# A change to a kernel

A Trainium2 kernel in Tile. Each change is traced through the code before it is run; then its result is given, and at the end why.

## The inputs

From the reference program:

~~~python
D_MODEL = 1024
BATCH = 1
SEQ = 256
DEPTH = 2
N_A_LAYERS = DEPTH // 2
N_B_LAYERS = DEPTH - N_A_LAYERS
EPS = 1e-6
D_RNN = D_MODEL
RG_HEADS = 4
RG_BLOCK = D_RNN // RG_HEADS
CONV_W = 4
RG_C = 8.0
HEAD_DIM = 128
N_HEADS = D_MODEL // HEAD_DIM
D_ATT = N_HEADS * HEAD_DIM
MOBA_BLOCK = 256
MOBA_TOPK = 3
Q_CHUNK = 16
NEG_INF = -1e30
kernel_name = 'hawk_moba_yoco_hybrid'
_drawn_inputs = setup_inputs
def setup_inputs(seed: int = 0) -> dict:
    key = jax.random.key(seed)
    ks = jax.random.split(key, 24)
    f32 = jnp.float32
    def nrm(k, shape, scale):
        return scale * jax.random.normal(k, shape, f32)
    a0 = jax.random.uniform(ks[12], (N_A_LAYERS, D_RNN), f32, 0.9, 0.999)
    s0 = a0 ** (1.0 / RG_C)
    return {
        'x': nrm(ks[0], (BATCH, SEQ, D_MODEL), 1.0),
        'c': nrm(ks[1], (BATCH, D_MODEL), 1.0),
        'mod_w': nrm(ks[2], (DEPTH, D_MODEL, 3 * D_MODEL), 0.5 * D_MODEL ** -0.5),
        'mod_b': nrm(ks[3], (DEPTH, 3 * D_MODEL), 0.02),
        'norm_g': 1.0 + nrm(ks[4], (DEPTH, D_MODEL), 0.02),
        'rg_w_in': nrm(ks[5], (N_A_LAYERS, D_MODEL, 2 * D_RNN), D_MODEL ** -0.5),
        'rg_conv_w': nrm(ks[6], (N_A_LAYERS, CONV_W, D_RNN), CONV_W ** -0.5),
        'rg_conv_b': nrm(ks[7], (N_A_LAYERS, D_RNN), 0.01),
        'rg_w_a': nrm(ks[8], (N_A_LAYERS, RG_HEADS, RG_BLOCK, RG_BLOCK), RG_BLOCK ** -0.5),
        'rg_b_a': nrm(ks[9], (N_A_LAYERS, D_RNN), 0.01),
        'rg_w_x': nrm(ks[10], (N_A_LAYERS, RG_HEADS, RG_BLOCK, RG_BLOCK), RG_BLOCK ** -0.5),
        'rg_b_x': nrm(ks[11], (N_A_LAYERS, D_RNN), 0.01),
        'rg_lambda': jnp.log(s0) - jnp.log1p(-s0),
        'rg_w_out': nrm(ks[13], (N_A_LAYERS, D_RNN, D_MODEL), D_RNN ** -0.5),
        'kv_norm_g': 1.0 + nrm(ks[14], (D_MODEL,), 0.02),
        'kv_mod_w': nrm(ks[15], (D_MODEL, 2 * D_MODEL), 0.5 * D_MODEL ** -0.5),
        'kv_mod_b': nrm(ks[16], (2 * D_MODEL,), 0.02),
        'w_kv': nrm(ks[17], (D_MODEL, 2 * D_ATT), D_MODEL ** -0.5),
        'att_w_in': nrm(ks[18], (N_B_LAYERS, D_MODEL, 2 * D_ATT), D_MODEL ** -0.5),
        'att_w_out': nrm(ks[19], (N_B_LAYERS, D_ATT, D_MODEL), D_ATT ** -0.5),
        'final_norm_g': 1.0 + nrm(ks[20], (D_MODEL,), 0.02),
    }
def setup_inputs(seed=0):
    import zlib
    import numpy as np
    out = dict(_drawn_inputs(seed))
    spreads = {}
    factors = {'norm_g': 8.0,
     'rg_conv_b': 7.406,
     'rg_b_a': 8.0,
     'rg_b_x': 8.0,
     'kv_norm_g': 8.0,
     'kv_mod_b': 8.0,
     'final_norm_g': 2.957}
    for name, (base, spread) in spreads.items():
        noise = np.random.default_rng([zlib.crc32(name.encode()), seed]).standard_normal(out[name].shape)
        drawn = base * np.exp(spread * noise) if base else spread * noise
        out[name] = jnp.asarray(drawn.astype(out[name].dtype))
    for name, factor in factors.items():
        out[name] = (out[name] * factor).astype(out[name].dtype)
    return out
~~~

## The kernel

This version passes the check below.

~~~python
import math
from contextlib import ExitStack
import concourse.bass as bass
import concourse.tile as tile
from concourse import mybir
from concourse.masks import make_identity
from concourse._compat import with_exitstack
F32 = mybir.dt.float32
F32R = mybir.dt.float32r
BF16 = mybir.dt.bfloat16
I32 = mybir.dt.int32
AF = mybir.ActivationFunctionType
ALU = mybir.AluOpType
AX = mybir.AxisListType
P = 128
D = 1024
KT = D // P
S = 256
ST = S // P
NH = 8
EPS = 1e-6
NEG = -1e30
NRAW = 11
NSPL = 3
NAHEAD = 2
NWARM = 30
MOD_ON_PE = {"m0", "mk", "g0"}
@with_exitstack
def kernel_body(ctx: ExitStack, tc: tile.TileContext, x, c, mod_w, mod_b, norm_g,
                       rg_w_in, rg_conv_w, rg_conv_b, rg_w_a, rg_b_a, rg_w_x, rg_b_x,
                       rg_lambda, rg_w_out, kv_norm_g, kv_mod_w, kv_mod_b, w_kv,
                       att_w_in, att_w_out, final_norm_g, out):
    nc = tc.nc
    V, A, PE, G = nc.vector, nc.scalar, nc.tensor, nc.gpsimd
    const = ctx.enter_context(tc.tile_pool(name="const", bufs=1))
    act = ctx.enter_context(tc.tile_pool(name="act", bufs=1))
    small = ctx.enter_context(tc.tile_pool(name="small", bufs=2))
    tmp = ctx.enter_context(tc.tile_pool(name="tmp", bufs=2))
    rawp = ctx.enter_context(tc.tile_pool(name="rawp", bufs=NRAW))
    splp = ctx.enter_context(tc.tile_pool(name="splp", bufs=NSPL))
    accp = ctx.enter_context(tc.tile_pool(name="accp", bufs=6, space=bass.MemoryType.PSUM))
    psp = ctx.enter_context(tc.tile_pool(name="psp", bufs=2, space=bass.MemoryType.PSUM))
    x, c, out = x[0], c[0], out[0]
    w_in, w_out = rg_w_in[0], rg_w_out[0]
    aw_in, aw_out = att_w_in[0], att_w_out[0]
    def rows(w, kt0, n):
        return w[kt0 * P:(kt0 + n) * P, :].rearrange("(k p) n -> p k n", p=P)
    def cols(w, c0, n):
        return w[:, c0:c0 + n].rearrange("(k p) n -> p k n", p=P)
    loads = []
    def want(name, shape, *src):
        loads.append((name, shape, src))
    def want_cols(nm, w, c0):
        for q in range(2):
            want(f"{nm}_{q}", [P, 4, 256], cols(w[q * 512:(q + 1) * 512], c0, 256))
    def want_rows(nm, w, k0=0, k1=KT):
        for k in range(k0, k1):
            want(f"{nm}_{k}", [P, D], w[k * P:(k + 1) * P, :])
    def want_pair(nm, w, i):
        want(f"{nm}_{i}", [P, 2, 512], rows(w, 2 * i, 2))
    for i in range(4):
        if i == 0:
            for k in range(2):
                want(f"m0h0_{k}", [P, KT, P], cols(mod_w[0], k * P, P))
                want(f"m0c0_{k}", [P, KT, P], cols(mod_w[0], D + k * P, P))
                want_rows("wu", w_in[:, 0:D], k, k + 1)
        else:
            want_cols(f"m0h{i}", mod_w[0], i * 256)
            want_cols(f"m0c{i}", mod_w[0], D + i * 256)
            want_rows("wu", w_in[:, 0:D], 2 * i, 2 * i + 2)
        want_pair("wga", w_in[:, D:D + 512], i)
    for j in range(2):
        want_cols(f"wg{2 + j}", w_in, D + (2 + j) * 256)
        for h in (2 * j, 2 * j + 1):
            want(f"wax{h}", [P, 4, 256], rg_w_a[0, h].rearrange("(k p) n -> p k n", p=P),
                 rg_w_x[0, h].rearrange("(k p) n -> p k n", p=P))
    want_rows("g0", mod_w[0][:, 2 * D:])
    for n in range(2):
        for q in range(4):
            want_pair(f"wo{n}", w_out[:, n * 512:(n + 1) * 512], q)
    for i in range(4):
        want_cols(f"mkh{i}", kv_mod_w, i * 256)
        want_cols(f"mkc{i}", kv_mod_w, D + i * 256)
        want_rows("wv", w_kv[:, D:], 2 * i, 2 * i + 2)
        want_pair("wka", w_kv[:, 0:512], i)
    for i in range(2, 4):
        want_cols(f"wk{i}", w_kv, i * 256)
    for i in range(4):
        want_cols(f"m1h{i}", mod_w[1], i * 256)
        want_cols(f"m1c{i}", mod_w[1], D + i * 256)
        want_rows("wgb", aw_in[:, D:], 2 * i, 2 * i + 2)
        want_pair("wqa", aw_in[:, 0:512], i)
    for i in range(2, 4):
        want_cols(f"wq{i}", aw_in, i * 256)
    want_rows("g1", mod_w[1][:, 2 * D:])
    for n in range(2):
        for q in range(4):
            want_pair(f"wo2{n}", aw_out[:, n * 512:(n + 1) * 512], q)
    index = {l[0]: i for i, l in enumerate(loads)}
    weights = [l[0] for l in loads if l[0][0] == "w"]
    windex = {n: i for i, n in enumerate(weights)}
    halves = {}
    got = {}
    def get(name):
        top = min(index[name] + NRAW, len(loads) - 1)
        while len(got) <= top:
            n, shape, src = loads[len(got)]
            t = rawp.tile(shape, F32, tag="raw", name=n)
            for i, sc in enumerate(src):
                nc.sync.dma_start(t if len(src) == 1 else t[:, 2 * i:2 * i + 2], sc)
            got[n] = t
        return got[name]
    def split_into(raw, hi, lo):
        A.copy(hi, raw)
        V.tensor_sub(lo, raw, hi.bitcast(F32))
    def wsplit(name):
        while len(halves) <= min(windex[name] + NAHEAD, len(weights) - 1):
            n = weights[len(halves)]
            t = get(n)
            shape = list(t.shape)
            hi = splp.tile(shape, F32R, tag="whi", name=n + "_hi")
            lo = splp.tile(shape, F32R, tag="wlo", name=n + "_lo")
            split_into(t, hi, lo)
            halves[n] = hi, lo
        return halves[name]
    def bank(name):
        return accp.tile([P, 512], F32, tag="acc", name=name)
    def pbank(name):
        return psp.tile([P, 512], F32, tag="ps", name=name)
    def mm3(o, ah, al, mh, ml, start, stop):
        PE.matmul(o, ah, mh, start=start, stop=False, skip_group_check=True)
        PE.matmul(o, ah, ml, start=False, stop=False, skip_group_check=True)
        PE.matmul(o, al, mh, start=False, stop=stop, skip_group_check=True)
    def gemm_T(banks, wh, wl, hh, hl, kt):
        for m in range(2 * len(banks)):
            gemm_m(banks, m, wh, wl, hh, hl, kt)
    def gemm_m(banks, m, wh, wl, hh, hl, kt):
        sl = slice(m * P, (m + 1) * P)
        mm3(banks[m // 2][:, (m % 2) * S:(m % 2 + 1) * S], wh[:, sl], wl[:, sl], hh[:, kt], hl[:, kt],
            kt == 0 and m % 2 == 0, kt == KT - 1)
    def proj_cols(name, hh, hl):
        b = bank("pj_" + name)
        for q in range(2):
            wh, wl = wsplit(f"{name}_{q}")
            for k in range(4):
                gemm_T([b], wh[:, k], wl[:, k], hh, hl, 4 * q + k)
        return b
    def pair_T(banks, name, hh, hl, i):
        wh, wl = wsplit(f"{name}_{i}")
        for k in range(2):
            gemm_T(banks, wh[:, k], wl[:, k], hh, hl, 2 * i + k)
    c8 = const.tile([KT, P], F32, name="c8")
    nc.sync.dma_start(c8, c.rearrange("(k p) -> k p", p=P))
    xr = act.tile([P, ST, D], F32, tag="xr", name="xr", bufs=2)
    for s in range(ST):
        nc.sync.dma_start(xr[:, s], x[s * P:(s + 1) * P, :])
    ones = const.tile([P, P], F32, name="ones")
    V.memset(ones, 1.0)
    ident = const.tile([P, P], F32, name="ident")
    make_identity(nc, ident)
    wm = pbank("warm")
    def warm(n):
        for _ in range(n):
            PE.matmul(wm[:, 0:P], ones, ones, start=True, stop=True)
    warm(7)
    maskf = const.tile([P, P], F32, name="maskf")
    G.memset(maskf, 0.0)
    G.affine_select(maskf, maskf, pattern=[[-1, P]], compare_op=ALU.is_ge, fill=NEG, base=0, channel_multiplier=1)
    pa = const.tile([64, P], F32, name="pa")
    pb = const.tile([88, P], F32, name="pb")
    G.dma_start(pa[0:48], mod_b.rearrange("l (k p) -> (l k) p", p=P))
    G.dma_start(pa[48:64], norm_g.rearrange("l (k p) -> (l k) p", p=P))
    G.dma_start(pb[0:32], rg_conv_w[0].rearrange("j (k p) -> (j k) p", p=P))
    for i, t in enumerate((rg_conv_b, rg_b_a, rg_b_x, rg_lambda)):
        G.dma_start(pb[32 + 8 * i:40 + 8 * i], t[0].rearrange("(k p) -> k p", p=P))
    G.dma_start(pb[64:72], kv_norm_g.rearrange("(k p) -> k p", p=P))
    G.dma_start(pb[72:88], kv_mod_b.rearrange("(k p) -> k p", p=P))
    sela = const.tile([P, 1], F32, name="sela")
    V.memset(sela, 0.0)
    selb = const.tile([P, 2, P], F32, name="selb")
    V.memset(selb, 0.0)
    for j in range(4):
        V.memset(sela[32 * j:32 * j + 1, :], 1.0)
        V.memset(selb[32 * j:32 * j + 1, j // 2], 1.0)
    pt = pbank("pt_c")
    PE.transpose(pt[:, 0:KT], c8, ident[0:KT, 0:KT])
    cT = const.tile([P, KT], F32, name="cT")
    V.tensor_copy(cT, pt[:, 0:KT])
    th = small.tile([P, KT], F32, name="cth")
    A.activation(th, cT, AF.Tanh, scale=0.5)
    V.scalar_tensor_tensor(th, th, 1.0, cT, ALU.add, ALU.mult)
    csT = const.tile([P, KT], F32, name="csT")
    V.tensor_scalar(csT, th, 0.5, None, ALU.mult)
    csB = const.tile([P, KT, 32], F32, name="csB")
    V.tensor_copy(csB, csT.unsqueeze(2).broadcast_to([P, KT, 32]))
    warm(NWARM)
    def rstd_of(ss, nm):
        n = ss.shape[-1]
        v = small.tile([P, n], F32, tag="rv", name="rv_" + nm)
        V.tensor_scalar(v, ss, 1.0 / D, EPS, ALU.mult, ALU.add)
        y = small.tile([P, n], F32, tag="ry", name="ry_" + nm)
        V.tensor_scalar(y.bitcast(I32), v.bitcast(I32), -0.5, float(0x5f3759df), ALU.mult, ALU.add)
        nv = small.tile([P, n], F32, tag="rn", name="rn_" + nm)
        V.tensor_scalar(nv, v, -0.5, None, ALU.mult)
        t = small.tile([P, n], F32, tag="rt", name="rt_" + nm)
        for _ in range(3):
            V.tensor_mul(t, y, y)
            V.tensor_mul(t, t, nv)
            V.scalar_tensor_tensor(y, t, 1.5, y, ALU.add, ALU.mult)
        return y
    def sumsq(row, ss, nm):
        sq = tmp.tile([P, D], F32, tag="xn", name="sq_" + nm, bufs=2)
        A.activation(sq, row, AF.Square, accum_out=ss)
    def norm_T(row, rstd, xnT, s, nm):
        xn = tmp.tile([P, D], F32, tag="xn", name="xn_" + nm, bufs=2)
        V.tensor_scalar(xn, row, rstd, None, ALU.mult)
        for q in range(2):
            ps = pbank(f"tp_{nm}{q}")
            for k in range(4):
                PE.transpose(ps[:, k * P:(k + 1) * P], xn[:, (4 * q + k) * P:(4 * q + k + 1) * P], ident)
            A.copy(xnT[:, 4 * q:4 * q + 4, s * P:(s + 1) * P], ps.rearrange("p (k n) -> p k n", n=P))
    def mod_part(nm, tag, parts):
        n = parts[0][0][0].shape[-1]
        part = tmp.tile([P, 2 * n], F32, tag="part", name=f"part{tag}")
        if nm in MOD_ON_PE:
            gv = pbank(f"gv{tag}")
            for w in range(2):
                for kt, (t, j) in enumerate(parts[w]):
                    q = kt % 4
                    PE.matmul(gv[32 * q:32 * q + 32, w * n:w * n + n], csB[:, kt, :], t[:, j, :],
                              start=(kt < 4), stop=(kt >= 4), tile_position=(0, 32 * q), skip_group_check=True)
            A.copy(part, gv[:, 0:2 * n])
            return part, sela
        for w in range(2):
            acc = part[:, w * n:w * n + n]
            for kt, (t, j) in enumerate(parts[w]):
                if kt == 0:
                    A.activation(acc, t[:, j], AF.Identity, scale=csT[:, 0:1])
                else:
                    V.scalar_tensor_tensor(acc, t[:, j], csT[:, kt:kt + 1], acc, ALU.mult, ALU.add)
        return part, ones[:, 0:1]
    def mod_h(nm, k0, n, parts, xnT, hi, lo, gain, bias1, bias):
        tag = f"{nm}{k0}"
        part, sv = mod_part(nm, tag, parts)
        cp = pbank(f"mc_{tag}")
        for k in range(2 * n):
            PE.matmul(cp[:, k:k + 1], part[:, k * P:(k + 1) * P], sv, start=True, stop=True, skip_group_check=True)
        sl = slice(k0, k0 + n)
        sh = small.tile([P, 2], F32, tag="sh", name=f"sh{tag}")
        gg = small.tile([P, 2], F32, tag="gg", name=f"gg{tag}")
        V.tensor_add(gg[:, 0:n], cp[:, n:2 * n], bias1[:, sl])
        V.tensor_mul(gg[:, 0:n], gg[:, 0:n], gain[:, sl])
        V.tensor_add(sh[:, 0:n], cp[:, 0:n], bias[:, sl])
        for k in range(n):
            hr = tmp.tile([P, S], F32, tag="hr", name=f"hr{tag}{k}", bufs=4)
            A.activation(hr, xnT[:, k0 + k], AF.Identity, bias=sh[:, k:k + 1], scale=gg[:, k:k + 1])
            split_into(hr, hi[:, k0 + k], lo[:, k0 + k])
    def mod_pair(nm, i, *args):
        parts = [[(get(f"{nm}{w}{i}_{r}"), j) for r in range(2) for j in range(4)] for w in "hc"]
        mod_h(nm, 2 * i, 2, parts, *args)
    def mod_one(nm, i, k, *args):
        parts = [[(get(f"{nm}{w}{i}_{k}"), j) for j in range(KT)] for w in "hc"]
        mod_h(nm, 2 * i + k, 1, parts, *args)
    def mod_gate(nm, src):
        gb = act.tile([P, D], F32, tag="gateB", name="gate_" + nm)
        row = const.tile([1, D], F32, tag="row", name="row_" + nm)
        G.dma_start(row, src)
        G.partition_broadcast(gb, row)
        if nm in MOD_ON_PE:
            gv = pbank("gv" + nm)
            for i in range(4):
                for k in range(2):
                    t = get(f"{nm}_{2 * i + k}")
                    for n in range(2):
                        j = 2 * n + k
                        PE.matmul(gv[32 * j:32 * j + 32, :], csB[:, 2 * i + k, :], t[:, n * 512:(n + 1) * 512],
                                  start=(i == 0), stop=(i == 3), tile_position=(0, 32 * j), skip_group_check=True)
            part = tmp.tile([P, 512], F32, tag="part", name="part" + nm)
            A.copy(part, gv)
            args = [(selb[:, n], part) for n in range(2)]
        else:
            acc = tmp.tile([P, D], F32, tag="rr", name="macc" + nm, bufs=1)
            for kt in range(KT):
                t = get(f"{nm}_{kt}")
                if kt == 0:
                    A.activation(acc, t, AF.Identity, scale=csT[:, 0:1])
                else:
                    V.scalar_tensor_tensor(acc, t, csT[:, kt:kt + 1], acc, ALU.mult, ALU.add)
            args = [(ones, acc[:, n * 512:(n + 1) * 512]) for n in range(2)]
        for n in range(2):
            ps = pbank(f"gt{nm}{n}")
            PE.matmul(ps, *args[n], start=True, stop=True)
            V.tensor_add(gb[:, n * 512:(n + 1) * 512], ps, gb[:, n * 512:(n + 1) * 512])
        return gb
    xnT = act.tile([P, KT, S], F32, tag="xnT", name="xnT0")
    ssx = small.tile([P, ST], F32, name="ssx")
    for s in range(ST):
        sumsq(xr[:, s], ssx[:, s:s + 1], f"a{s}")
    get("m0h0_0")
    rstd = rstd_of(ssx, "a")
    for s in range(ST):
        norm_T(xr[:, s], rstd[:, s:s + 1], xnT, s, f"a{s}")
        warm(3)
    pt = pbank("pt_a")
    PE.transpose(pt[:, 0:64], pa, ident[0:64, 0:64])
    paT = const.tile([P, 64], F32, name="paT")
    V.tensor_copy(paT, pt[:, 0:64])
    modbT = paT[:, 0:48].rearrange("p (l w k) -> p l w k", l=2, w=3)
    normT = paT[:, 48:64].rearrange("p (l k) -> p l k", l=2)
    b1T = const.tile([P, 2, KT], F32, name="b1T")
    V.tensor_scalar(b1T, modbT[:, :, 1, :], 1.0, None, ALU.add)
    h0_h = act.tile([P, KT, S], F32R, tag="hAh", name="h0_hi")
    h0_l = act.tile([P, KT, S], F32R, tag="hAl", name="h0_lo")
    ub = [bank(f"u{i}") for i in range(4)]
    gb = [bank(f"ga{i}") for i in range(2)]
    args0 = (xnT, h0_h, h0_l, normT[:, 0], b1T[:, 0], modbT[:, 0, 0])
    def u_rows(*kts):
        w = [wsplit(f"wu_{kt}") for kt in kts]
        for m in range(KT):
            for kt, (wh, wl) in zip(kts, w):
                gemm_m(ub, m, wh, wl, h0_h, h0_l, kt)
    mod_one("m0", 0, 0, *args0)
    mod_one("m0", 0, 1, *args0)
    u_rows(0)
    mod_pair("m0", 1, *args0)
    u_rows(1)
    pair_T(gb, "wga", h0_h, h0_l, 0)
    pt = pbank("pt_b")
    PE.transpose(pt[:, 0:88], pb, ident[0:88, 0:88])
    pbT = const.tile([P, 88], F32, name="pbT")
    V.tensor_copy(pbT, pt[:, 0:88])
    cwT = pbT[:, 0:32].rearrange("p (j k) -> p j k", j=4)
    cbT = pbT[:, 32:40]
    baT = pbT[:, 40:48]
    hbx = const.tile([P, KT], F32, name="hbx")
    V.tensor_scalar(hbx, pbT[:, 48:56], 0.5, None, ALU.mult)
    lamT = pbT[:, 56:64]
    kvnT = pbT[:, 64:72]
    kvbT = pbT[:, 72:88].rearrange("p (w k) -> p w k", w=2)
    kvb1T = const.tile([P, KT], F32, name="kvb1T")
    V.tensor_scalar(kvb1T, kvbT[:, 1], 1.0, None, ALU.add)
    nl = const.tile([P, KT], F32, name="nl")
    V.tensor_scalar(nl, lamT, -1.0, None, ALU.mult)
    na = const.tile([P, KT], F32, name="na")
    V.tensor_tensor(na, lamT, nl, ALU.min)
    ee = const.tile([P, KT], F32, name="ee")
    A.activation(ee, na, AF.Exp)
    uu = const.tile([P, KT], F32, name="uu")
    V.tensor_scalar(uu, ee, 1.0, None, ALU.add)
    ln = const.tile([P, KT], F32, name="ln")
    A.activation(ln, uu, AF.Ln)
    um = const.tile([P, KT], F32, name="um")
    V.tensor_scalar(um, uu, -1.0, None, ALU.add)
    V.tensor_sub(um, ee, um)
    ur = const.tile([P, KT], F32, name="ur")
    V.reciprocal(ur, uu)
    V.tensor_mul(um, um, ur)
    V.tensor_add(um, um, ln)
    sp = const.tile([P, KT], F32, name="sp")
    V.scalar_tensor_tensor(sp, nl, 0.0, um, ALU.max, ALU.add)
    p4 = const.tile([P, KT], F32, name="p4")
    n8 = const.tile([P, KT], F32, name="n8")
    V.tensor_scalar(p4, sp, 4.0, None, ALU.mult)
    V.tensor_scalar(n8, sp, -8.0, None, ALU.mult)
    for i in range(1, 4):
        if i < 3:
            mod_pair("m0", i + 1, *args0)
        if i < 3:
            u_rows(2 * i)
            u_rows(2 * i + 1)
        else:
            u_rows(6, 7)
        pair_T(gb, "wga", h0_h, h0_l, i)
    last = []
    def table(i):
        if last:
            tc.add_manual_dep(i.ins, last[0].ins.name, mybir.DependencyInfo(
                mybir.DependencyClass.NoSync, mybir.DependencyReason.DATA), reason="function tables")
        last[:] = [i]
    def silu2(b, sgt, i):
        tg = tmp.tile([P, 512], F32, tag="tg", name=f"tg_{b.name}")
        A.activation(tg, b, AF.Tanh, scale=0.5)
        V.scalar_tensor_tensor(sgt[:, 2 * i:2 * i + 2].rearrange("p k s -> p (k s)"), tg, 1.0, b, ALU.add, ALU.mult)
    sg = act.tile([P, KT, S], F32, tag="sg", name="sg0")
    uc = act.tile([P, KT, S], F32, tag="uc", name="uc")
    for i in range(2):
        silu2(gb[i], sg, i)
    def conv(m):
        u = ub[m // 2][:, (m % 2) * S:(m % 2 + 1) * S]
        A.activation(uc[:, m], u, AF.Identity, bias=cbT[:, m:m + 1], scale=cwT[:, 3, m:m + 1])
        for sft in range(1, 4):
            V.scalar_tensor_tensor(uc[:, m, sft:], u[:, 0:S - sft], cwT[:, 3 - sft, m:m + 1], uc[:, m, sft:],
                                   ALU.mult, ALU.add)
    for m in range(KT):
        conv(m)
    y_h = act.tile([P, KT, S], F32R, tag="yh", name="y0_hi")
    y_l = act.tile([P, KT, S], F32R, tag="yl", name="y0_lo")
    wg = act.tile([P, KT, S], F32, tag="xr", name="wgx", bufs=2)
    for j in range(2):
        silu2(proj_cols(f"wg{2 + j}", h0_h, h0_l), sg, 2 + j)
        aq = act.tile([P, 8, S], F32, tag=("vr", "kT")[j], name=f"aq{j}")
        ag, qg = aq[:, 0:4], aq[:, 4:8]
        rr = tmp.tile([P, 4, S], F32, tag="rr", name=f"rr{j}", bufs=1)
        js = slice(4 * j, 4 * j + 4)
        for h in range(2):
            d0 = 4 * j + 2 * h
            uh = tmp.tile([P, 2, S], F32R, tag="uh", name=f"uh{d0}")
            ul = tmp.tile([P, 2, S], F32R, tag="ul", name=f"ul{d0}")
            split_into(uc[:, d0:d0 + 2], uh, ul)
            wh, wl = wsplit(f"wax{2 * j + h}")
            pr = bank(f"pa{d0}")
            px = bank(f"px{d0}")
            for w, b in ((0, pr), (2, px)):
                for k in range(2):
                    for m in range(2):
                        sl = slice(m * P, (m + 1) * P)
                        mm3(b[:, m * S:(m + 1) * S], wh[:, w + k, sl], wl[:, w + k, sl], uh[:, k], ul[:, k],
                            k == 0 and m == 0, k == 1)
            tx = tmp.tile([P, 2, S], F32, tag="tg", name=f"tx{d0}")
            for m in range(2):
                dd = slice(d0 + m, d0 + m + 1)
                table(A.activation(rr[:, 2 * h + m], pr[:, m * S:(m + 1) * S], AF.Sigmoid, bias=baT[:, dd]))
            for m in range(2):
                dd = slice(d0 + m, d0 + m + 1)
                table(A.activation(tx[:, m], px[:, m * S:(m + 1) * S], AF.Tanh, bias=hbx[:, dd], scale=0.5))
            V.scalar_tensor_tensor(wg[:, d0:d0 + 2], tx, 1.0, uc[:, d0:d0 + 2], ALU.add, ALU.mult)
        for m in range(4):
            dd = slice(4 * j + m, 4 * j + m + 1)
            table(A.activation(ag[:, m], rr[:, m], AF.Exp, scale=n8[:, dd]))
            table(A.activation(rr[:, m], rr[:, m], AF.Tanh, scale=p4[:, dd]))
        table(A.activation(qg, rr, AF.Sqrt, scale=0.0625))
        V.scalar_tensor_tensor(wg[:, js], ag, 1.0, wg[:, js], ALU.add, ALU.mult)
        V.tensor_mul(wg[:, js], qg, wg[:, js])
        for m in range(4):
            V.tensor_tensor_scan(qg[:, m], ag[:, m], wg[:, 4 * j + m], 0.0, ALU.mult, ALU.add)
        for i in (2 * j, 2 * j + 1):
            sl = slice(2 * i, 2 * i + 2)
            V.tensor_mul(sg[:, sl], qg[:, 2 * i - 4 * j:2 * i - 4 * j + 2], sg[:, sl])
            split_into(sg[:, sl], y_h[:, sl], y_l[:, sl])
    def out_rows(name, hh, hl, done):
        for n in range(2):
            w = {}
            bs = [bank(f"r_{name}{n}{s}") for s in range(ST)]
            order = [(kt, s) for kt in range(KT) for s in range(ST)]
            if n == 1:
                order = [(kt, s) for kt in range(4) for s in range(ST)]
                order += [(kt, s) for s in range(ST) for kt in range(4, KT)]
            for kt, s in order:
                q = kt // 2
                if q not in w:
                    w[q] = wsplit(f"{name}{n}_{q}")
                wh, wl = w[q]
                sl = slice(s * P, (s + 1) * P)
                PE.matmul(bs[s], hh[:, kt, sl], wh[:, kt % 2], start=(kt == 0), stop=False)
                PE.matmul(bs[s], hh[:, kt, sl], wl[:, kt % 2], start=False, stop=False)
                PE.matmul(bs[s], hl[:, kt, sl], wh[:, kt % 2], start=False, stop=(kt == KT - 1))
                if kt == KT - 1:
                    done(n, s, bs[s])
    def resid(gate, src, dst):
        def f(n, s, b):
            sl = slice(n * 512, (n + 1) * 512)
            V.tensor_mul(dst[:, s, sl], b, gate[:, sl])
            V.tensor_add(dst[:, s, sl], dst[:, s, sl], src[:, s, sl])
        return f
    gate0 = mod_gate("g0", mod_b[0:1, 2 * D:3 * D])
    x1 = act.tile([P, ST, D], F32, tag="xr", name="x1", bufs=2)
    out_rows("wo", y_h, y_l, resid(gate0, xr, x1))
    x1T = act.tile([P, KT, S], F32, tag="xnT", name="x1T")
    for s in range(ST):
        ssx = small.tile([P, 1], F32, tag="ss", name=f"ss_b{s}")
        sumsq(x1[:, s], ssx, f"b{s}")
        norm_T(x1[:, s], rstd_of(ssx, f"b{s}"), x1T, s, f"b{s}")
    hk_h = act.tile([P, KT, S], F32R, tag="yh", name="hk_hi")
    hk_l = act.tile([P, KT, S], F32R, tag="yl", name="hk_lo")
    vr = act.tile([P, ST, D], F32, tag="vr", name="vr")
    kT = act.tile([P, NH, S], F32, tag="kT", name="kT")
    def modk(i):
        mod_pair("mk", i, x1T, hk_h, hk_l, kvnT, kvb1T, kvbT[:, 0])
    def copy2(dst, i, b):
        A.copy(dst[:, 2 * i:2 * i + 2].rearrange("p k s -> p (k s)"), b)
    vb = [[bank(f"v{s}{n}") for n in range(2)] for s in range(ST)]
    kb = [bank(f"k{i}") for i in range(2)]
    modk(0)
    for i in range(4):
        if i < 3:
            modk(i + 1)
        for kt in (2 * i, 2 * i + 1):
            wh, wl = wsplit(f"wv_{kt}")
            for s in range(ST):
                ss = slice(s * P, (s + 1) * P)
                for n in range(2):
                    ns = slice(n * 512, (n + 1) * 512)
                    mm3(vb[s][n], hk_h[:, kt, ss], hk_l[:, kt, ss], wh[:, ns], wl[:, ns], kt == 0, kt == KT - 1)
        pair_T(kb, "wka", hk_h, hk_l, i)
    for i in range(2):
        copy2(kT, i, kb[i])
    for s in range(ST):
        for n in range(2):
            A.copy(vr[:, s, n * 512:(n + 1) * 512], vb[s][n])
    for i in range(2, 4):
        copy2(kT, i, proj_cols(f"wk{i}", hk_h, hk_l))
    h1_h = act.tile([P, KT, S], F32R, tag="hAh", name="h1_hi")
    h1_l = act.tile([P, KT, S], F32R, tag="hAl", name="h1_lo")
    sg2 = act.tile([P, KT, S], F32, tag="sg", name="sg2")
    qT = act.tile([P, NH, S], F32, tag="uc", name="qT")
    def mod1(i):
        mod_pair("m1", i, x1T, h1_h, h1_l, normT[:, 1], b1T[:, 1], modbT[:, 1, 0])
    gb = [bank(f"g2{i}") for i in range(4)]
    qb = [bank(f"q{i}") for i in range(2)]
    mod1(0)
    for i in range(4):
        if i < 3:
            mod1(i + 1)
        for kt in (2 * i, 2 * i + 1):
            wh, wl = wsplit(f"wgb_{kt}")
            gemm_T(gb, wh, wl, h1_h, h1_l, kt)
        pair_T(qb, "wqa", h1_h, h1_l, i)
    for i in range(2):
        copy2(qT, i, qb[i])
    for i in range(4):
        silu2(gb[i], sg2, i)
    o_h = act.tile([P, KT, S], F32R, tag="yh", name="o_hi")
    o_l = act.tile([P, KT, S], F32R, tag="yl", name="o_lo")
    scale = 1.0 / math.sqrt(P)
    identb = const.tile([P, P], BF16, name="identb")
    V.tensor_copy(identb, ident)
    maskb = const.tile([P, P], BF16, name="maskb")
    V.tensor_copy(maskb, maskf)
    def attend(h):
        sc = pbank(f"sc{h}")
        PE.matmul(sc[:, 0:P], identb, maskb, start=True, stop=False, skip_group_check=True)
        PE.matmul(sc[:, 2 * P:3 * P], identb, maskb, start=False, stop=False, skip_group_check=True)
        PE.matmul(sc[:, 0:P], qT[:, h, 0:P], kT[:, h, 0:P], start=False, stop=False, skip_group_check=True)
        PE.matmul(sc[:, P:3 * P], qT[:, h, P:S], kT[:, h, :], start=False, stop=True, skip_group_check=True)
        mx = small.tile([P, 2], F32, tag="mx", name=f"mx{h}")
        V.reduce_max(mx[:, 0:1], sc[:, 0:P], axis=AX.X)
        V.reduce_max(mx[:, 1:2], sc[:, P:3 * P], axis=AX.X)
        V.tensor_scalar(mx, mx, -scale, None, ALU.mult)
        pr = tmp.tile([P, 3 * P], F32, tag="uh", name=f"prob{h}")
        sm = small.tile([P, 2], F32, tag="sm", name=f"sm{h}")
        A.activation(pr[:, 0:P], sc[:, 0:P], AF.Exp, bias=mx[:, 0:1], scale=scale, accum_out=sm[:, 0:1])
        A.activation(pr[:, P:], sc[:, P:3 * P], AF.Exp, bias=mx[:, 1:2], scale=scale, accum_out=sm[:, 1:2])
        V.reciprocal(sm, sm)
        A.activation(pr[:, 0:P], pr[:, 0:P], AF.Identity, scale=sm[:, 0:1])
        A.activation(pr[:, P:], pr[:, P:], AF.Identity, scale=sm[:, 1:2])
        pp = pbank(f"pp{h}")
        for t in range(3):
            PE.transpose(pp[:, t * P:(t + 1) * P], pr[:, t * P:(t + 1) * P], ident)
        pT = tmp.tile([P, 3 * P], F32, tag="ul", name=f"pT{h}")
        A.copy(pT, pp[:, 0:3 * P])
        oT = pbank(f"oT{h}")
        hs = slice(h * P, (h + 1) * P)
        PE.matmul(oT[:, 0:S], vr[:, 0, hs], pT[:, 0:S], start=True, stop=False, skip_group_check=True)
        PE.matmul(oT[:, P:S], vr[:, 1, hs], pT[:, S:], start=False, stop=True, skip_group_check=True)
        V.scalar_tensor_tensor(sg2[:, h], oT[:, 0:S], 0.5, sg2[:, h], ALU.mult, ALU.mult)
        split_into(sg2[:, h], o_h[:, h], o_l[:, h])
    for i in range(2):
        attend(2 * i)
        attend(2 * i + 1)
        copy2(qT, 2 + i, proj_cols(f"wq{2 + i}", h1_h, h1_l))
    for h in range(4, 8):
        attend(h)
    gate1 = mod_gate("g1", mod_b[1:2, 2 * D:3 * D])
    fgB = tmp.tile([P, D], F32, tag="a2", name="fgB", bufs=1)
    row = const.tile([1, D], F32, tag="row", name="row_f")
    G.dma_start(row, final_norm_g.rearrange("(o n) -> o n", o=1))
    G.partition_broadcast(fgB, row)
    x2 = act.tile([P, ST, D], F32, tag="xr", name="x2", bufs=2)
    r2 = resid(gate1, x1, x2)
    def fin(n, s, b):
        r2(n, s, b)
        if n == 1:
            ssx = small.tile([P, 1], F32, tag="ss", name=f"ss_f{s}")
            sumsq(x2[:, s], ssx, f"f{s}")
            rstd = rstd_of(ssx, f"f{s}")
            ot = tmp.tile([P, D], F32, tag="xn", name=f"ot{s}", bufs=2)
            V.scalar_tensor_tensor(ot, x2[:, s], rstd, fgB, ALU.mult, ALU.mult)
            nc.sync.dma_start(out[s * P:(s + 1) * P, :], ot)
    out_rows("wo2", o_h, o_l, fin)
_INS = ['x', 'c', 'mod_w', 'mod_b', 'norm_g', 'rg_w_in', 'rg_conv_w', 'rg_conv_b', 'rg_w_a',
        'rg_b_a', 'rg_w_x', 'rg_b_x', 'rg_lambda', 'rg_w_out', 'kv_norm_g', 'kv_mod_w',
        'kv_mod_b', 'w_kv', 'att_w_in', 'att_w_out', 'final_norm_g']
_OUTS = [((1, 256, 1024), 'float32')]
def kernel(**inputs):
    import numpy as _np
    import concourse.bacc as _bacc
    import concourse.tile as _tile
    from concourse import mybir as _mybir
    from concourse.bass_utils import run_bass_kernel_spmd as _run
    nc = _bacc.Bacc("TRN2", target_bir_lowering=False, num_devices=1)
    arrays, args = {}, []
    for name in _INS:
        a = _np.ascontiguousarray(inputs[name])
        arrays[f"in_{name}_dram"] = a
        args.append(nc.dram_tensor(f"in_{name}_dram", a.shape, _mybir.dt.from_np(a.dtype), kind="ExternalInput").ap())
    for i, (shape, dtype) in enumerate(_OUTS):
        dt = _mybir.dt.from_np(_np.dtype(dtype))
        args.append(nc.dram_tensor(f"out_{i}_dram", shape, dt, kind="ExternalOutput").ap())
    with _tile.TileContext(nc) as tc:
        kernel_body(tc, *args)
    r = _run(nc, [arrays], core_ids=[0])
    got = tuple(r.results[0][f"out_{i}_dram"] for i in range(len(_OUTS)))
    return got[0]
~~~

## The check

Each version is built for the chip and then run in the instruction-level simulator with its race detector on. The run must end, and the outputs must be finite and agree with the reference within bounds. A version can fail by a data race, a semaphore race, a deadlock, NaN or inf, wrong values, a read of memory that it has not written, or a refusal by the build. The simulator fills memory that was never written with NaN and refuses most reads of bytes that still belong to an earlier tile. Tile gives a tile its slot at its first write; tiles of one tag take their slots in the order in which the code first writes them, while other ready work may be reordered; a deadlock over slots is found when the kernel is built. The race detector takes semaphore waits and drains, with what follows from them, as order. Queue order serves between TensorE's matmuls and transposes, except in the row-tile case below; on another engine it does not order a compute instruction's write after an earlier compute instruction's read, whatever the distance. It also counts as data races, when nothing orders them, two engines on one PSUM bank and 32-partition quadrant, reads included; two matmuls from different row tiles of one tiling mode into one bank and quadrant; and two Pool instructions in which different Q7 cores both read or both write the same 16 partitions, the cores being counted from each operand's start partition. A wait on an engine's compute instruction covers its earlier compute instructions. Most reads of SBUF or PSUM bytes last written under another tensor's name are refused, padding included.

## Change 1, to the kernel above

~~~diff
--- before.py
+++ after.py
@@ -25,21 +25,216 @@
 NAHEAD = 2
 NWARM = 30
 MOD_ON_PE = {"m0", "mk", "g0"}
+class Plan:
+    SETS = {AF.Exp: "e", AF.Tanh: "es", AF.Sigmoid: "s", AF.Sqrt: "q", AF.Ln: "l"}
+    def __init__(self, nc, tc):
+        self.nc, self.tc = nc, tc
+        self.ops, self.slots, self.tiles = [], {}, {}
+    def engine(self, name):
+        return _Recorder(self, name, getattr(self.nc, name))
+    def pool(self, pool, bufs):
+        return _Pool(self, pool, bufs)
+    @staticmethod
+    def _region(ap):
+        t = ap.tensor
+        dims = ap.ap
+        step, p0 = dims[0][0], ap.start_partition()
+        lo = ap.offset - p0 * step if step else ap.offset
+        hi = lo + sum(abs(s) * (n - 1) for s, n in dims[1:]) + 1
+        if ap.space == bass.MemoryType.PSUM:
+            lo, hi, p0, p1 = 0, 1, 0, P
+        else:
+            p1 = p0 + dims[0][1]
+        return t.name, p0, p1, lo, hi
+    def record(self, eng, fn, args, kw, call):
+        outs = [kw.get("out", args[0] if args else None)]
+        if kw.get("accum_out") is not None:
+            outs.append(kw["accum_out"])
+        ins = [v for v in list(args) + list(kw.values()) if isinstance(v, bass.AP) and not any(v is o for o in outs)]
+        sb = lambda aps: [self._region(a) for a in aps if a.tensor.name in self.tiles]
+        self.ops.append(dict(i=len(self.ops), eng=eng, fn=fn, call=call, w=sb(outs), r=sb(ins),
+                             cost=self._cost(eng, fn, outs[0], ins, args, kw),
+                             sets=self.SETS.get(kw.get("func", args[2] if fn == "activation" else None), "")))
+    @staticmethod
+    def _free(ap):
+        return math.prod(ap.shape[1:])
+    def _cost(self, eng, fn, out, ins, args, kw):
+        psum = any(a.space == bass.MemoryType.PSUM for a in ins)
+        if fn == "dma_start":
+            return 50 if eng == "sync" else 1000
+        if eng == "tensor":
+            if fn == "transpose":
+                return 56
+            n = self._free(out)
+            if ins[-1].dtype != F32:
+                return max(25, n / 2.4 + 2.5)
+            return max(50, n / 0.6 + 5) / (4 if kw.get("tile_position") else 1)
+        n = self._free(ins[0]) if ins else self._free(out)
+        if eng == "scalar":
+            ptr = sum(isinstance(kw.get(k), bass.AP) for k in ("bias", "scale"))
+            return n / 1.2 + (52 if psum else 93) + 95 * ptr + (104 if "accum_out" in kw else 0)
+        if eng == "gpsimd":
+            return 100 + 2.1 * n
+        fast = not psum and fn in ("tensor_scalar", "tensor_copy", "memset")
+        return n / (1.92 if fast else 0.96) + 70 + (60 if psum else 0)
+    def _edges(self):
+        hist, users = {}, {}
+        for o in self.ops:
+            o["pre"] = pre = {}
+            for acc, reg in [(1, r) for r in o["w"]] + [(0, r) for r in o["r"]]:
+                name, p0, p1, lo, hi = reg
+                h = hist.setdefault(name, [])
+                if not h:
+                    key, k = self.tiles[name]
+                    bufs = self.slots[key]["bufs"]
+                    if k >= bufs:
+                        for u in users.get(self.slots[key]["names"][k - bufs], ()):
+                            pre[u] = 1
+                for j, jw, jr in h:
+                    if (acc or jw) and j != o["i"] and jr[0] < p1 and p0 < jr[1] and jr[2] < hi and lo < jr[3]:
+                        pre[j] = 1
+                h.append((o["i"], acc, (p0, p1, lo, hi)))
+                users.setdefault(name, set()).add(o["i"])
+                if acc:
+                    h[:] = [e for e in h if e[0] == o["i"] or not (
+                        p0 <= e[2][0] and e[2][1] <= p1 and lo <= e[2][2] and e[2][3] <= hi)]
+    LAT = 150
+    def _lat(self, a, b):
+        if a["fn"] == "dma_start":
+            return 2100 + 1456
+        if a["eng"] == b["eng"]:
+            return 0 if a["eng"] in ("tensor", "sync") else 60
+        return self.LAT
+    def order(self):
+        self._edges()
+        ops = self.ops
+        n = len(ops)
+        succ = [[] for _ in ops]
+        for o in ops:
+            for j in o["pre"]:
+                succ[j].append(o["i"])
+        prev = {}
+        for o in ops:
+            if o["eng"] in ("sync", "gpsimd", "tensor"):
+                if o["eng"] in prev:
+                    succ[prev[o["eng"]]].append(o["i"])
+                    if o["eng"] != "tensor":
+                        o["pre"].setdefault(prev[o["eng"]], 0)
+                    else:
+                        o["chain"] = prev["tensor"]
+                prev[o["eng"]] = o["i"]
+        tail = [0.0] * n
+        for i in range(n - 1, -1, -1):
+            o = ops[i]
+            t = 0
+            for j in succ[i]:
+                real = i in ops[j]["pre"] and ops[j]["pre"][i]
+                if o["fn"] == "dma_start" and not real:
+                    gap = 1456
+                else:
+                    gap = o["cost"] + (self._lat(o, ops[j]) if real else 0)
+                t = max(t, tail[j] + gap)
+            tail[i] = t if succ[i] else o["cost"]
+        left = [len(o["pre"]) for o in ops]
+        free = {e: 0.0 for e in ("tensor", "vector", "scalar", "gpsimd", "sync")}
+        ready = {e: [] for e in free}
+        at = [0.0] * n
+        start, fin = [None] * n, [0.0] * n
+        queue, cur = 0.0, "e"
+        for o in ops:
+            if not left[o["i"]]:
+                ready[o["eng"]].append(o["i"])
+        done = 0
+        while done < n:
+            best = None
+            for e, rs in ready.items():
+                if not rs:
+                    continue
+                ests = [(max(free[e], at[i]), i) for i in rs]
+                t0 = min(t for t, _ in ests)
+                if e == "tensor":
+                    i = min(i for t, i in ests if t <= t0 + self.WAIT)
+                elif e in ("sync", "gpsimd"):
+                    i = min(i for _, i in ests)
+                else:
+                    def key(ti):
+                        t, i = ti
+                        k = tail[i] - (t - t0)
+                        if e == "scalar" and ops[i]["sets"] and cur not in ops[i]["sets"]:
+                            k -= self.SWITCH
+                        return -k, i
+                    i = min((x for x in ests if x[0] <= t0 + self.WAIT), key=key)[1]
+                t = max(free[e], at[i])
+                if best is None or t < best[0]:
+                    best = t, e, i
+            t, e, i = best
+            o = ops[i]
+            ready[e].remove(i)
+            if o["sets"] and cur not in o["sets"]:
+                cur = o["sets"][0]
+                free[e] = max(free[e], t) + 1280
+                t = free[e]
+            start[i] = t
+            fin[i] = t + o["cost"]
+            free[e] = fin[i]
+            if o["fn"] == "dma_start" and e == "sync":
+                queue = max(queue, t + 1100) + 1456
+                fin[i] = queue
+                free[e] = t + 450
+            done += 1
+            for j in succ[i]:
+                if i in ops[j]["pre"]:
+                    if ops[j]["pre"][i]:
+                        lat = 1000 if o["fn"] == "dma_start" else self._lat(o, ops[j])
+                        at[j] = max(at[j], fin[i] + lat)
+                    else:
+                        at[j] = max(at[j], start[i])
+                    left[j] -= 1
+                    if not left[j]:
+                        ready[ops[j]["eng"]].append(j)
+        self.span = max(fin)
+        return sorted(range(n), key=lambda i: (start[i], i))
+    WAIT, SWITCH = 300, 4000
+    def issue(self):
+        with self.tc.manual_schedule():
+            for i in self.order():
+                self.ops[i]["call"]()
+class _Recorder:
+    def __init__(self, plan, name, eng):
+        self.plan, self.name, self.eng = plan, name, eng
+    def __getattr__(self, fn):
+        f = getattr(self.eng, fn)
+        def call(*args, **kw):
+            self.plan.record(self.name, fn, args, kw, lambda: f(*args, **kw))
+        return call
+class _Pool:
+    def __init__(self, plan, pool, bufs):
+        self.plan, self.p, self.bufs = plan, pool, bufs
+    def tile(self, shape, dtype, name, tag=None, bufs=None):
+        bufs = bufs or self.bufs
+        t = self.p.tile(shape, dtype, name=name, tag=tag or name, bufs=bufs)
+        key = (id(self.p), tag or name)
+        s = self.plan.slots.setdefault(key, dict(bufs=bufs, names=[]))
+        assert s["bufs"] == bufs, (tag, name)
+        self.plan.tiles[t.tensor.name] = (key, len(s["names"]))
+        s["names"].append(t.tensor.name)
+        return t
 @with_exitstack
 def kernel_body(ctx: ExitStack, tc: tile.TileContext, x, c, mod_w, mod_b, norm_g,
                        rg_w_in, rg_conv_w, rg_conv_b, rg_w_a, rg_b_a, rg_w_x, rg_b_x,
                        rg_lambda, rg_w_out, kv_norm_g, kv_mod_w, kv_mod_b, w_kv,
                        att_w_in, att_w_out, final_norm_g, out):
     nc = tc.nc
-    V, A, PE, G = nc.vector, nc.scalar, nc.tensor, nc.gpsimd
-    const = ctx.enter_context(tc.tile_pool(name="const", bufs=1))
-    act = ctx.enter_context(tc.tile_pool(name="act", bufs=1))
-    small = ctx.enter_context(tc.tile_pool(name="small", bufs=2))
-    tmp = ctx.enter_context(tc.tile_pool(name="tmp", bufs=2))
-    rawp = ctx.enter_context(tc.tile_pool(name="rawp", bufs=NRAW))
-    splp = ctx.enter_context(tc.tile_pool(name="splp", bufs=NSPL))
-    accp = ctx.enter_context(tc.tile_pool(name="accp", bufs=6, space=bass.MemoryType.PSUM))
-    psp = ctx.enter_context(tc.tile_pool(name="psp", bufs=2, space=bass.MemoryType.PSUM))
+    plan = Plan(nc, tc)
+    V, A, PE, G, SP = (plan.engine(e) for e in ("vector", "scalar", "tensor", "gpsimd", "sync"))
+    const = plan.pool(ctx.enter_context(tc.tile_pool(name="const", bufs=1)), 1)
+    act = plan.pool(ctx.enter_context(tc.tile_pool(name="act", bufs=1)), 1)
+    small = plan.pool(ctx.enter_context(tc.tile_pool(name="small", bufs=2)), 2)
+    tmp = plan.pool(ctx.enter_context(tc.tile_pool(name="tmp", bufs=2)), 2)
+    rawp = plan.pool(ctx.enter_context(tc.tile_pool(name="rawp", bufs=NRAW)), NRAW)
+    splp = plan.pool(ctx.enter_context(tc.tile_pool(name="splp", bufs=NSPL)), NSPL)
+    accp = plan.pool(ctx.enter_context(tc.tile_pool(name="accp", bufs=6, space=bass.MemoryType.PSUM)), 6)
+    psp = plan.pool(ctx.enter_context(tc.tile_pool(name="psp", bufs=2, space=bass.MemoryType.PSUM)), 2)
     x, c, out = x[0], c[0], out[0]
     w_in, w_out = rg_w_in[0], rg_w_out[0]
     aw_in, aw_out = att_w_in[0], att_w_out[0]
@@ -105,9 +300,9 @@
         top = min(index[name] + NRAW, len(loads) - 1)
         while len(got) <= top:
             n, shape, src = loads[len(got)]
-            t = rawp.tile(shape, F32, tag="raw", name=n)
+            t = rawp.tile(shape, F32, tag="raw", name=n, bufs=NRAW)
             for i, sc in enumerate(src):
-                nc.sync.dma_start(t if len(src) == 1 else t[:, 2 * i:2 * i + 2], sc)
+                SP.dma_start(t if len(src) == 1 else t[:, 2 * i:2 * i + 2], sc)
             got[n] = t
         return got[name]
     def split_into(raw, hi, lo):
@@ -118,15 +313,15 @@
             n = weights[len(halves)]
             t = get(n)
             shape = list(t.shape)
-            hi = splp.tile(shape, F32R, tag="whi", name=n + "_hi")
-            lo = splp.tile(shape, F32R, tag="wlo", name=n + "_lo")
+            hi = splp.tile(shape, F32R, tag="whi", name=n + "_hi", bufs=NSPL)
+            lo = splp.tile(shape, F32R, tag="wlo", name=n + "_lo", bufs=NSPL)
             split_into(t, hi, lo)
             halves[n] = hi, lo
         return halves[name]
     def bank(name):
-        return accp.tile([P, 512], F32, tag="acc", name=name)
+        return accp.tile([P, 512], F32, tag="acc", name=name, bufs=6)
     def pbank(name):
-        return psp.tile([P, 512], F32, tag="ps", name=name)
+        return psp.tile([P, 512], F32, tag="ps", name=name, bufs=2)
     def mm3(o, ah, al, mh, ml, start, stop):
         PE.matmul(o, ah, mh, start=start, stop=False, skip_group_check=True)
         PE.matmul(o, ah, ml, start=False, stop=False, skip_group_check=True)
@@ -150,14 +345,15 @@
         for k in range(2):
             gemm_T(banks, wh[:, k], wl[:, k], hh, hl, 2 * i + k)
     c8 = const.tile([KT, P], F32, name="c8")
-    nc.sync.dma_start(c8, c.rearrange("(k p) -> k p", p=P))
+    SP.dma_start(c8, c.rearrange("(k p) -> k p", p=P))
     xr = act.tile([P, ST, D], F32, tag="xr", name="xr", bufs=2)
     for s in range(ST):
-        nc.sync.dma_start(xr[:, s], x[s * P:(s + 1) * P, :])
+        SP.dma_start(xr[:, s], x[s * P:(s + 1) * P, :])
     ones = const.tile([P, P], F32, name="ones")
     V.memset(ones, 1.0)
     ident = const.tile([P, P], F32, name="ident")
-    make_identity(nc, ident)
+    G.memset(ident, 0.0)
+    G.affine_select(ident, ident, pattern=[[-1, P]], compare_op=ALU.not_equal, fill=1.0, base=0, channel_multiplier=1)
     wm = pbank("warm")
     def warm(n):
         for _ in range(n):
@@ -371,12 +567,6 @@
         else:
             u_rows(6, 7)
         pair_T(gb, "wga", h0_h, h0_l, i)
-    last = []
-    def table(i):
-        if last:
-            tc.add_manual_dep(i.ins, last[0].ins.name, mybir.DependencyInfo(
-                mybir.DependencyClass.NoSync, mybir.DependencyReason.DATA), reason="function tables")
-        last[:] = [i]
     def silu2(b, sgt, i):
         tg = tmp.tile([P, 512], F32, tag="tg", name=f"tg_{b.name}")
         A.activation(tg, b, AF.Tanh, scale=0.5)
@@ -419,16 +609,16 @@
             tx = tmp.tile([P, 2, S], F32, tag="tg", name=f"tx{d0}")
             for m in range(2):
                 dd = slice(d0 + m, d0 + m + 1)
-                table(A.activation(rr[:, 2 * h + m], pr[:, m * S:(m + 1) * S], AF.Sigmoid, bias=baT[:, dd]))
+                A.activation(rr[:, 2 * h + m], pr[:, m * S:(m + 1) * S], AF.Sigmoid, bias=baT[:, dd])
             for m in range(2):
                 dd = slice(d0 + m, d0 + m + 1)
-                table(A.activation(tx[:, m], px[:, m * S:(m + 1) * S], AF.Tanh, bias=hbx[:, dd], scale=0.5))
+                A.activation(tx[:, m], px[:, m * S:(m + 1) * S], AF.Tanh, bias=hbx[:, dd], scale=0.5)
             V.scalar_tensor_tensor(wg[:, d0:d0 + 2], tx, 1.0, uc[:, d0:d0 + 2], ALU.add, ALU.mult)
         for m in range(4):
             dd = slice(4 * j + m, 4 * j + m + 1)
-            table(A.activation(ag[:, m], rr[:, m], AF.Exp, scale=n8[:, dd]))
-            table(A.activation(rr[:, m], rr[:, m], AF.Tanh, scale=p4[:, dd]))
-        table(A.activation(qg, rr, AF.Sqrt, scale=0.0625))
+            A.activation(ag[:, m], rr[:, m], AF.Exp, scale=n8[:, dd])
+            A.activation(rr[:, m], rr[:, m], AF.Tanh, scale=p4[:, dd])
+        A.activation(qg, rr, AF.Sqrt, scale=0.0625)
         V.scalar_tensor_tensor(wg[:, js], ag, 1.0, wg[:, js], ALU.add, ALU.mult)
         V.tensor_mul(wg[:, js], qg, wg[:, js])
         for m in range(4):
@@ -575,8 +765,9 @@
             rstd = rstd_of(ssx, f"f{s}")
             ot = tmp.tile([P, D], F32, tag="xn", name=f"ot{s}", bufs=2)
             V.scalar_tensor_tensor(ot, x2[:, s], rstd, fgB, ALU.mult, ALU.mult)
-            nc.sync.dma_start(out[s * P:(s + 1) * P, :], ot)
+            SP.dma_start(out[s * P:(s + 1) * P, :], ot)
     out_rows("wo2", o_h, o_l, fin)
+    plan.issue()
 _INS = ['x', 'c', 'mod_w', 'mod_b', 'norm_g', 'rg_w_in', 'rg_conv_w', 'rg_conv_b', 'rg_w_a',
         'rg_b_a', 'rg_w_x', 'rg_b_x', 'rg_lambda', 'rg_w_out', 'kv_norm_g', 'kv_mod_w',
         'kv_mod_b', 'w_kv', 'att_w_in', 'att_w_out', 'final_norm_g']
~~~

### Trace

1. Hunks in order.
- Adds `Plan`, `_Recorder`, `_Pool`. Calls are recorded, given edges, sorted by modelled start time and replayed inside `tc.manual_schedule()`.
- Wraps five engines and eight pools. Buffer counts are unchanged: `raw` 11, `whi`/`wlo` 3, `acc` 6, `ps` 2.
- `get`, `wsplit`, `bank`, `pbank` pass explicit `bufs`; loads go through `SP`.
- `c8` and `xr` loads go through `SP`; `ident` comes from `G.memset` plus `G.affine_select`.
- Removes `table` and its calls around the ScalarE activations on `rr`, `tx`, `ag`, `qg`.
- The output store goes through `SP`; `plan.issue()` ends the body.

2. Does `assert s["bufs"] == bufs` fire? `xr`: 2 for `xr`, `wgx`, `x1`, `x2`. `xn`: 2 for `sq_`, `xn_`, `ot`. `rr`: 1 for `rr{j}` and `maccg1`. `hr` is 4, `a2` is 1, and the rest take the pool default. Every tag agrees with itself.

3. Is `ident` right and written before use? The affine value is p − n. `not_equal` keeps the zero off the diagonal and `fill=1.0` lands on it, the convention under which `is_ge` leaves `maskf` zero for p ≥ n. It is SBUF, legal for GpSimd. Its Pool neighbours are its own memset and the `maskf` pair; all span 128 partitions from 0, so each core keeps its 16. `_edges` places the select after the memset and the `pt_c` transpose after the select.

4. What leaves with `table`? Only `NoSync` edges, no semaphore wait. The Trainium skill, "ScalarE: Activation LUTs", says the compiler back end puts a table load before each activation that needs one, so values do not depend on that chain. The data order on `rr[:, m]` (Exp reads, Tanh overwrites) is kept by the test `(acc or jw)` on overlapping ranges.

5. Can the data edges lose a dependency? Ranges are bounding boxes. `xnT[:, 0:4, 0:128]` spans 0..896, and `xnT[:, 0:4, 128:256]` spans 128..1024; the second does not cover the first, so both stay. A pruned entry overlaps the new write and already has an edge to it. PSUM tiles count as one region, so `start=True` into `u0` at `kt == 0, m == 0` stays ahead of every other matmul there. All edges point to lower indices, so `order()` ends.

6. Are the slot edges complete? At a tile's first access:
`for u in users.get(self.slots[key]["names"][k - bufs], ()): pre[u] = 1`.
`users` is filled in the same forward pass, so it holds only accesses recorded before this one. The edge is complete only if every reader of tile k − bufs precedes the first write of tile k in the code.

7. Test on `raw`. `top = min(index[name] + NRAW, ...)` and `while len(got) <= top` load indices up to `index + 11`. The list begins 0 `m0h0_0`, 1 `m0c0_0`, 2 `wu_0`, 3 `m0h0_1`, 4 `m0c0_1`, 5 `wu_1`, 6 `wga_0`, 7–10 `m0h1`/`m0c1`, 11 `wu_2`, 12 `wu_3`, 13 `wga_1`.
- First trip: `get("m0h0_0")` records loads 0..11, twelve tiles on eleven slots. Tile 0's readers, the `gv` matmuls of `mod_part`, come later in `mod_one`. Load 11 gets one slot edge: load 0.
- Next: `mod_one` builds `parts` first, so `get` of tile 1 records load 12 before tile 1 is read. Tile 3 records loads 13 and 14, with tiles 2 and 3 unread.
- Middle: in `wsplit`, `t = get(n)` precedes `split_into(t, hi, lo)`; `wu_6` (25) records load 36 before its split.
- End: the loads number 36 + 8 + 8 + 32 + 32 + 8 + 8 = 132; `get` of tile 120 records load 131 before tile 120 is read.
The slot-reusing loads traced here all lack the edge to the readers.

8. Where does `order()` put load 11? With `queue = max(queue, t + 1100) + 1456`, `c8` ends at 2556 and the `xr` halves at 4012 and 5468. Raw load j ends at 5468 + 1456·(j + 1): 6924 for j = 0, 8380 for 1, 9836 for 2. Load 11 is ready at 6924 + 1000 = 7924, and the sync queue has been free since 14 · 450 = 6300.
Which raw tile is finished by then?
- Tiles 1..10 cannot be read before 9380.
- Tile 0's readers write `gvm00`, `ps` tile 7, which waits for the users of tile 5, `tp_a11`. That chain runs through the second Square (6468 + 1050), the twelve `rstd_of` ops and `norm_T`, past 10000.
So `sorted(..., key=(start[i], i))` issues load 11 with all eleven slots held and no reader of any of them issued. Load 12, at 9380, likewise precedes tile 1's readers.

9. What does that do? A tile takes its slot at its first write, and a slot returns only after all accessors of its holder. Before the change, Tile's scheduler held load 11 back and ran other ready work until a reader finished. Now the kernel supplies the order itself, and in it the twelfth `raw` write stands ahead of every instruction that could free a slot. The body of `manual_schedule` is left out. If it holds that order as one sequence, the write waits on a release that lies behind it: a slot deadlock, met while building. If it fixed only per-engine order, the sync queue would stall until the `gv` matmuls or the `wu_0` split finish, and none of these needs load 11.

10. Same gap on `whi`/`wlo`? Usually `windex + 2` on three slots replaces `windex − 1`, already read. The exception is `u_rows(6, 7)`: `w = [wsplit(f"wu_{kt}") for kt in kts]` reaches weight 12, `wg2_0`, mapped to the slot of weight 9, `wu_6`, before any `wu_6` matmul is recorded. Those matmuls interleave with `wu_7`'s in each `ub` bank. The copy for `wg2_0` may therefore be issued while `wu_6`, `wu_7` and `wga_3` hold all three slots. `out_rows` of `wo` at `n == 1` repeats it: `q = 2` is still read for `s = 1` after `wsplit` of `q = 3` has split one further weight. Both come later than step 8.

11. Tag `ps`: `wm` is tile 0, and `tp_a00` (tile 2) waits only for the 37 warm matmuls recorded so far, not the six `warm(3)` ones. At 218 each those six run from about 8400 to 9700, near the first transpose. A late one leaves a single free bank for a while; the `A.copy` of `tp_a00` releases it. This is a possible stall, not a certain cycle.

12. Weighing. Operands, data edges and `ident` hold by steps 2 to 5. The missing reuse edge on `raw` is certain: the plan is deterministic, and load 11 is issued at 7924 with no slot free. It comes first; the `whi`/`wlo` cases rank second and `ps` last. A pass needs the manual schedule to let other engines' later work overtake the blocked load, and a read of stale bytes needs it to force the slot. The forecast is a deadlock over `raw` slots, reported at build.

Verdict before the run: it deadlocks (chance of passing: 14 in 100).

### Result

The version deadlocked.

~~~text
DeadlockException: Deadlock detected!
Tile m1h1_0_440 (needed by I-1947, InstDMACopy from kernel.py::208) is waiting for a slot of tag 'raw' of pool 'rawp' (bufs=11); all of that tag's slots are held by m1c0_1_421, wgb_0_431, wgb_1_434, wk2_0_401, wk2_1_411, wk3_0_414, wk3_1_417, wka_3_400, wqa_0_437, wv_6_398, wv_7_399.
If the tiles on a line above must be live at the same time, raise bufs= for their tag or give some of them another tag.
  line 790, in kernel: with _tile.TileContext(nc) as tc:
~~~

## Trying a fix

Steps 6 and 7 found it: `get("wk2_0")` records the load of `m1h1_0`, eleven entries later, before `wk2_0` is split. `wk2_0` is among the eleven holders of `raw` (bufs=11). Steps 10 and 11 name the same slip on `whi`/`wlo` and `wm`.

~~~diff
--- before.py
+++ after.py
@@ -23,5 +23,5 @@
 NRAW = 11
 NSPL = 3
-NAHEAD = 2
+NAHEAD = 1
 NWARM = 30
 MOD_ON_PE = {"m0", "mk", "g0"}
@@ -298,5 +298,5 @@
     got = {}
     def get(name):
-        top = min(index[name] + NRAW, len(loads) - 1)
+        top = index[name]
         while len(got) <= top:
             n, shape, src = loads[len(got)]
@@ -355,6 +355,6 @@
     G.memset(ident, 0.0)
     G.affine_select(ident, ident, pattern=[[-1, P]], compare_op=ALU.not_equal, fill=1.0, base=0, channel_multiplier=1)
-    wm = pbank("warm")
     def warm(n):
+        wm = pbank(f"warm{len(plan.ops)}")
         for _ in range(n):
             PE.matmul(wm[:, 0:P], ones, ones, start=True, stop=True)
~~~

A load is now recorded when first wanted; the widest gap, from unread `g0_0` to `wo0_0`, is eight, below eleven. One split ahead keeps three slots enough when two weights stay live, and each warm burst owns a complete `ps` tile. Every reuse edge then names its readers, while the plan may still start loads early. Bank counts are unchanged. The new order could expose another stall or race, but the slot cycle should be gone. Chance of passing: 78 in 100.

The patched version read memory that it had not written, or went out of bounds.

~~~text
RuntimeError: Attempt to read data for sbuf tensor y0_lo_229 (id: 129) accessed memory that's uninitialized
~~~

### A second try, on top of the first

The build now ends, so the `raw` deadlock is gone and a second fault that it hid shows: a read of `y0_lo_229` before its bytes are written. In `order()`, `succ` first takes every edge of `o["pre"]`; the line `succ[prev[o["eng"]]].append(o["i"])` then adds the previous op of the queue again, even when it is already a data predecessor. The later loop subtracts one from `left[j]` for each entry, so two for one edge. In `out_rows`, the matmul on `hl` has three predecessors: the matmul before it in the same bank, the write of `y_l`, and the copy of `wh`. The first takes two counts, the copy the third, and the matmul is ready before `tensor_sub` fills `y_l`. One guard there mends it for `tensor`, `sync` and `gpsimd`.

~~~diff
--- before.py
+++ after.py
@@ -118,5 +118,6 @@
             if o["eng"] in ("sync", "gpsimd", "tensor"):
                 if o["eng"] in prev:
-                    succ[prev[o["eng"]]].append(o["i"])
+                    if prev[o["eng"]] not in o["pre"]:
+                        succ[prev[o["eng"]]].append(o["i"])
                     if o["eng"] != "tensor":
                         o["pre"].setdefault(prev[o["eng"]], 0)
~~~

Each edge now stands once in `succ`, so `left` reaches zero only after all predecessors have been placed, and a sort by start time keeps writers ahead of readers. The queue edges without data are still added. All edges point backwards, so the loop ends, and the reuse edges completed in the first try now bind fully. The order shifts again, which could expose a remaining slot stall or race; no other count in the plan looks doubled. Chance of passing: 80 in 100.

The patched version passed the check.

The run confirms that the version passes with all four hunks; no hunk was tested alone, and the patched version was not run on a chip. The patch cures both faults for the check. It gives up free timing of the warm matmuls, which now rotate through the `ps` banks, and it splits one weight ahead where the change split two. "Every reuse edge then names its readers" is false: the edge of `x1` points at `xr`, which `resid` still reads afterwards, so the slot that `x1` can take is the one of `wgx`. The slot rule in `_edges` should be mended there.

## Why change 1 failed

A first write needs a free slot of its tag, as the first message says, so a supplied order must not leave every release behind work that itself waits for that write. The edge of `m1h1_0` in `_edges` could not secure this: it named only the load of `wk2_0`, whose split was recorded later. Before the change Tile ordered the work itself.

The second rule comes from the loop in `order()`: an op is ready when each distinct predecessor has been counted once. Before the change no such count existed, and Tile followed the data dependencies directly.

On a chip. The build stops while the instructions are being ordered, so no program exists and nothing reaches a chip.

The trace in hindsight. The trace found the missing edge on `raw` but named the wrong place and missed the second fault. Steps 6 and 7 decided the deadlock, and the count of 132 loads holds. Step 7 is false where it says that `get` of tile 120 records load 131: `wsplit("wq3_0")` has already called `get` of `wo20_0` (load 124), which records up to load 131. Tile 120 is still unread then, so the edge is missing all the same.

Step 12 is false where it says of load 11 "It comes first": the build stopped at load 91. Step 9 rested on the left-out `manual_schedule`, and the verdict took its one-sequence guess. Load 11 got its slot, so the per-engine branch likely held, and the trace never followed it to `mod1`. There ScalarE and VectorE both run the splits and read the `m1` tiles, so a reader of the blocked load likely stood in a queue ahead of the work that frees a slot.

Step 5 checked that the data edges exist, and step 12 took that as enough. Neither checked that `order()` counts each edge once. The gap of step 10 was not reported by a run; the patched version closes it with one split ahead, and the doubt of step 11 with a tile for each `warm` call.

To carry over. When a kernel supplies its own instruction order, check that each slot-reuse edge covers all readers of the tile whose slot is reused, including those written after the new tile's first write. Then follow a prefetched tile whose readers share an engine queue with the readers of the tiles holding the slots. Check also that the scheduler counts each edge once, above all where a queue edge and a data edge join the same two instructions.
